# A change to a kernel

A Trainium2 kernel in Tile. Each change is traced through the code before it is run; then its result is given, and at the end why.

## The inputs

From the reference program:

~~~python
D_MODEL = 1024
BATCH = 1
SEQ = 512
DEPTH = 2
HEAD_DIM = 64
GRID_W = 64
BLOCK = 128
NA_HEADS = 8
NA_ROW_K = 8
NA_COL_K = 16
SW_Q_HEADS = 8
SW_KV_HEADS = 2
SW_WINDOW = 128
DIFF_HEADS = 4
N_BRANCH = 3
BRANCH_W = 512
D_FF = 2816
ROPE_THETA = 10000.0
EPS = 1e-6
NEG = -1e30
A_W = NA_HEADS * HEAD_DIM
B_QW = SW_Q_HEADS * HEAD_DIM
B_KVW = SW_KV_HEADS * HEAD_DIM
C_QKW = 2 * DIFF_HEADS * HEAD_DIM
C_VW = DIFF_HEADS * 2 * HEAD_DIM
SPLIT_SIZES = (A_W, A_W, A_W, B_QW, B_KVW, B_KVW, C_QKW, C_QKW, C_VW, N_BRANCH * D_MODEL)
IN_COLS = sum(SPLIT_SIZES)
kernel_name = "hybrid_natten_swa_diffattn_macaron_encoder"
_drawn_inputs = setup_inputs
def setup_inputs(seed: int = 0) -> dict:
    key = jax.random.key(seed)
    ks = jax.random.split(key, 24)
    L, D, F = DEPTH, D_MODEL, D_FF
    def nrm(k, shape, scale):
        return jax.random.normal(k, shape, jnp.float32) * scale
    def gain(k, n):
        return 1.0 + nrm(k, (L, n), 0.05)
    return {
        "x": nrm(ks[0], (BATCH, SEQ, D), 1.0),
        "ffn1_pre_g": gain(ks[1], D),
        "ffn1_w_gu": nrm(ks[2], (L, D, 2 * F), D ** -0.5),
        "ffn1_w_down": nrm(ks[3], (L, F, D), F ** -0.5),
        "ffn1_post_g": gain(ks[4], D),
        "mix_pre_g": gain(ks[5], D),
        "w_in": nrm(ks[6], (L, D, IN_COLS), D ** -0.5),
        "na_rpb": nrm(ks[7], (L, NA_HEADS, 2 * NA_ROW_K - 1, 2 * NA_COL_K - 1), 0.5),
        "sw_sink": nrm(ks[8], (L, SW_Q_HEADS), 1.0),
        "diff_lambda_q1": nrm(ks[9], (L, HEAD_DIM), 0.1),
        "diff_lambda_k1": nrm(ks[10], (L, HEAD_DIM), 0.1),
        "diff_lambda_q2": nrm(ks[11], (L, HEAD_DIM), 0.1),
        "diff_lambda_k2": nrm(ks[12], (L, HEAD_DIM), 0.1),
        "diff_subln_g": gain(ks[13], 2 * HEAD_DIM),
        "w_branch": nrm(ks[14], (L, N_BRANCH, BRANCH_W, D), BRANCH_W ** -0.5),
        "b_gate": nrm(ks[15], (L, N_BRANCH, D), 0.1),
        "w_out": nrm(ks[16], (L, D, D), D ** -0.5),
        "mix_post_g": gain(ks[17], D),
        "ffn2_pre_g": gain(ks[18], D),
        "ffn2_w_gu": nrm(ks[19], (L, D, 2 * F), D ** -0.5),
        "ffn2_w_down": nrm(ks[20], (L, F, D), F ** -0.5),
        "ffn2_post_g": gain(ks[21], D),
    }
def setup_inputs(seed=0):
    import zlib
    import numpy as np
    out = dict(_drawn_inputs(seed))
    spreads = {}
    factors = {'sw_sink': 8.0, 'diff_lambda_q1': 2.938, 'ffn2_post_g': 2.669}
    for name, (base, spread) in spreads.items():
        noise = np.random.default_rng([zlib.crc32(name.encode()), seed]).standard_normal(out[name].shape)
        drawn = base * np.exp(spread * noise) if base else spread * noise
        out[name] = __import__('jax').numpy.asarray(drawn.astype(out[name].dtype))
    for name, factor in factors.items():
        out[name] = (out[name] * factor).astype(out[name].dtype)
    return out
~~~

## The kernel

This version passes the check below.

~~~python
import math
from contextlib import ExitStack
import numpy as np
import concourse.bass as bass
import concourse.tile as tile
from concourse import mybir
from concourse._compat import with_exitstack
F32 = mybir.dt.float32
F32R = mybir.dt.float32r
AF = mybir.ActivationFunctionType
ALU = mybir.AluOpType
AX = mybir.AxisListType
P = 128
L = 2
D = 1024
KD = D // P
T = 512
NT = T // P
FF = 2816
KF = FF // P
HALVES = (slice(0, T // 2), slice(T // 2, T))
WHOLE = slice(0, T)
EPS = 1e-6
NEG = -1e30
WB = 8
FIRST = 4
TAIL_FF, TAIL_MIX = 1, 2
NBLOCKS = L * (
    2 * (2 * KF * KD + KF * KD + FIRST * KD + TAIL_FF * KF) + (54 + FIRST) * KD + 3 * 4 * KD + KD * KD + TAIL_MIX * KD
)
NTILES = NBLOCKS // WB
QA, KA, VA, QB, KB, VB, QC, KC, VC, GL = 0, 4, 8, 12, 16, 17, 18, 22, 26, 30
COLS = {}
NCOLS = 0
for _l in range(L):
    for _n, _w in (
        ("ffn1_pre_g", 8),
        ("ffn1_post_g", 8),
        ("mix_pre_g", 8),
        ("mix_post_g", 8),
        ("ffn2_pre_g", 8),
        ("ffn2_post_g", 8),
        ("b_gate", 24),
        ("diff_subln_g", 1),
    ):
        COLS[_n, _l] = NCOLS
        NCOLS += _w
ROWN = ("diff_lambda_q1", "diff_lambda_k1", "diff_lambda_q2", "diff_lambda_k2", "sw_sink")
ROWW = 4 * 64 + 8
RPBW = 80
CONSTW = 384 + 128
TABLEW = 512 + 512 + 512 + 384
def window(i):
    return max(0, i - 1), min(NT, i + 2)
def shape_constants():
    t = np.zeros((P, TABLEW), np.float32)
    d = np.arange(P) % 64
    inv = np.float32(10000.0) ** (-np.arange(0, 64, 2, dtype=np.float32) / np.float32(64))
    ang = np.arange(T, dtype=np.float32)[None, :] * inv[d % 32][:, None]
    t[:, 0:512] = np.cos(ang)
    t[:, 512:1024] = np.sin(ang) * np.where(d < 32, -1.0, 1.0)[:, None]
    at = 1024
    ci = np.arange(P) % 16
    for i, deltas in ((0, (0, 1)), (3, (-1, 0)), (1, (-1, 0, 1))):
        q = 16 * i + ci
        start = np.clip(q - 8, 0, 48)
        for dl in deltas:
            k = 16 * (i + dl) + ci
            ok = (k[None, :] >= start[:, None]) & (k[None, :] < start[:, None] + 16)
            t[:, at : at + P] = np.where(ok, 0.0, NEG)
            at += P
    c = np.zeros((P, CONSTW), np.float32)
    at = 0
    q = np.arange(P)[:, None]
    for dl in (-1, 0, 1):
        k = P * dl + np.arange(P)[None, :]
        c[:, at : at + P] = np.where(np.abs(q - k) <= 128, 0.0, NEG)
        at += P
    c[:, at : at + P] = np.eye(P)
    return t, c
@with_exitstack
def encoder_kernel(ctx: ExitStack, tc: tile.TileContext, order, xT, wts, cols, rows, rpb, consts, tables, out):
    nc = tc.nc
    PSUM = bass.MemoryType.PSUM
    cp = ctx.enter_context(tc.tile_pool(name="cp", bufs=1))
    sb = ctx.enter_context(tc.tile_pool(name="sb", bufs=1))
    ps = ctx.enter_context(tc.tile_pool(name="ps", bufs=1, space=PSUM))
    dr = ctx.enter_context(tc.tile_pool(name="dr", bufs=1, space=bass.MemoryType.DRAM))
    phase = [None]
    BUFS = {"h": 8, "x": 24, "t": 6, "r": 2, "wr": 3, "wh": 3, "wl": 3}
    ABUFS = {"f": {"a": 2 * KF}, "m": {"rr": 3, "tx": 6, "st": 16, "g": 10, "s": 8, "pt": 4}}
    PBUFS = {"mm": 3, "at": 4, "o": 1}
    def open_phase(kind):
        pool = ExitStack()
        phase[0] = (kind, pool.enter_context(tc.tile_pool(name=nm("ph"), bufs=1, reuse_waits="tile")))
        return pool
    serial = [0]
    def nm(s):
        serial[0] += 1
        return f"{s}{serial[0]}"
    def big(tag, dt=F32, shape=(P, T), name="v"):
        if tag in BUFS:
            return sb.tile(list(shape), dt, tag=tag, name=nm(name), bufs=BUFS[tag])
        kind, pool = phase[0]
        return pool.tile(list(shape), dt, tag=tag, name=nm(name), bufs=ABUFS[kind][tag])
    def small(tag, w=4, bufs=4):
        return sb.tile([P, w], F32, tag=tag, name=nm(tag), bufs=bufs)
    def bank(tag):
        return ps.tile([P, T], F32, tag=tag, name=nm(tag), bufs=PBUFS[tag])
    V, A, G, PE = nc.vector, nc.scalar, nc.gpsimd, nc.tensor
    def f(t):
        return t.bitcast(F32)
    cons = cp.tile([P, CONSTW], F32, tag="cons", name="cons")
    colt = cp.tile([P, NCOLS], F32, tag="colt", name="colt")
    rowt = cp.tile([P, L, ROWW], F32, tag="rowt", name="rowt")
    ones = cp.tile([P, P], F32, tag="ones", name="ones")
    half = cp.tile([P, NCOLS], F32, tag="half", name="half")
    nlam = cp.tile([P, L], F32, tag="nlam", name="nlam")
    nsink = cp.tile([P, L, 8], F32, tag="nsink", name="nsink")
    gsub = cp.tile([P, L], F32, tag="gsub", name="gsub")
    eps_t = cp.tile([P, 1], F32, tag="eps", name="eps_t")
    maskB = cons[:, 0:384]
    ident = cons[:, 384:512]
    h = [big("h", name="h") for _ in range(KD)]
    nc.scalar.dma_start(colt, cols)
    nc.scalar.dma_start(cons, consts)
    for hs in HALVES:
        for b in range(KD):
            nc.sync.dma_start(h[b][:, hs], xT[b * P : (b + 1) * P, hs])
    G.memset(ones, 1.0)
    G.memset(eps_t, EPS)
    V.tensor_scalar(out=half, in0=colt, scalar1=0.5, scalar2=None, op0=ALU.mult)
    def col(name, l, b=0, t=None):
        c = COLS[name, l] + b
        return (colt if t is None else t)[:, c : c + 1]
    state = {"raw": None, "tile": None}
    HB = WB // 2
    def wblk(name, l, r, c):
        n = len(order)
        if n % WB == 0:
            raw = sb.tile([P, WB, P], F32, tag="wr", name=nm("wr"), bufs=BUFS["wr"])
            nc.sync.dma_start(raw.rearrange("p a b -> p (a b)"), wts[n // WB])
            state["raw"] = raw
        if n % HB == 0:
            raw = state["raw"][:, n % WB : n % WB + HB, :]
            hi, lo = (
                sb.tile([P, HB, P], F32R, tag=t, name=nm(t), bufs=BUFS[t]) for t in ("wh", "wl")
            )
            A.activation(hi, raw, AF.Copy)
            V.tensor_tensor(out=lo, in0=raw, in1=f(hi), op=ALU.subtract)
            state["tile"] = (hi, lo)
        order.append((name, l, r, c))
        hi, lo = state["tile"]
        return hi[:, n % HB, :], lo[:, n % HB, :]
    def mm3(acc, w, x, start, stop):
        PE.matmul(acc, w[0], x[0], start=start, stop=False)
        PE.matmul(acc, w[0], x[1], start=False, stop=False)
        PE.matmul(acc, w[1], x[0], start=False, stop=stop)
    def dense(blocks, X, tags=("mm",), cs=WHOLE, accs=None):
        accs = accs or [bank(tags[i % len(tags)]) for i in range(len(blocks))]
        n = len(X)
        for k in range(n):
            x = X[k][0][:, cs], X[k][1][:, cs]
            for acc, (name, l, r0, c) in zip(accs, blocks):
                mm3(acc[:, cs], wblk(name, l, r0 + k, c), x, k == 0, k == n - 1)
        return accs
    def dense1(name, l, c, X, r0=0, tag="mm"):
        return dense([(name, l, r0, c)], X, (tag,))[0]
    def split(src, tag="a", scale=None, shape=(P, T)):
        hi = big(tag, F32R, shape, name="hi")
        lo = big(tag, F32R, shape, name="lo")
        if scale is None:
            A.activation(hi, src, AF.Copy)
            V.tensor_tensor(out=lo, in0=src, in1=f(hi), op=ALU.subtract)
        else:
            A.activation(hi, src, AF.Copy, scale=scale)
            V.scalar_tensor_tensor(out=lo, in0=src, scalar=scale, in1=f(hi), op0=ALU.mult, op1=ALU.subtract)
        return hi, lo
    def inv_rms(parts, n, nt, extra=None):
        tot = bank("at")
        for t in range(nt):
            c = slice(t * P, (t + 1) * P)
            for i, sq in enumerate(parts):
                PE.matmul(tot[:, t : t + 1], sq[:, c], ones[:, 0:1], start=i == 0, stop=i == len(parts) - 1)
        ms, r = small("ms"), small("rs")
        if extra is None:
            V.tensor_scalar(out=ms[:, :nt], in0=tot[:, :nt], scalar1=1.0 / n, scalar2=EPS, op0=ALU.mult, op1=ALU.add)
        else:
            V.scalar_tensor_tensor(
                out=ms[:, :nt], in0=tot[:, :nt], scalar=1.0 / n, in1=extra, op0=ALU.mult, op1=ALU.add
            )
        A.activation(r[:, :nt], ms[:, :nt], AF.Sqrt)
        V.reciprocal(out=r[:, :nt], in_=r[:, :nt])
        dg = big("t", name="dg")
        for t in range(nt):
            V.tensor_scalar(
                out=dg[:, t * P : (t + 1) * P], in0=ident, scalar1=r[:, t : t + 1], scalar2=None, op0=ALU.mult
            )
        rep = bank("at")
        PE.matmul(rep[:, : nt * P], ones, dg[:, : nt * P], start=True, stop=True)
        return rep[:, : nt * P], ms
    class Squares:
        def __init__(self):
            self.acc, self.last, self.seen = None, [None, None], []
        def add(self, src, cs=WHOLE, last=False):
            if not last and cs not in self.seen and WHOLE not in self.seen:
                if self.acc is None:
                    self.acc = big("t", name="ss")
                self.seen.append(cs)
                A.activation(self.acc[:, cs], src, AF.Square)
                return
            sq = big("t", name="sq")
            A.activation(sq[:, cs], src, AF.Square)
            if last:
                for i, hs in enumerate(HALVES):
                    if cs == WHOLE or cs == hs:
                        self.last[i] = sq
            else:
                G.tensor_tensor(out=self.acc[:, cs], in0=self.acc[:, cs], in1=sq[:, cs], op=ALU.add)
    def begin(update, gcol, first, X):
        s = Squares()
        accs = None
        for i, hs in enumerate(HALVES):
            update(i)
            for b in range(KD):
                hi, lo = X[b]
                A.activation(hi[:, hs], h[b][:, hs], AF.Copy, scale=gcol(b))
                V.scalar_tensor_tensor(
                    out=lo[:, hs], in0=h[b][:, hs], scalar=gcol(b), in1=f(hi)[:, hs], op0=ALU.mult, op1=ALU.subtract
                )
            for b in range(KD):
                s.add(h[b][:, hs], hs, last=b == KD - 1)
            accs = dense(first, X, ("mm", "at"), hs, accs)
        return accs, s
    def finish_rms(s, want_e2):
        sq = big("t", name="sq")
        for hs, q in zip(HALVES, s.last):
            G.tensor_tensor(out=sq[:, hs], in0=s.acc[:, hs], in1=q[:, hs], op=ALU.add)
        rep, ms = inv_rms([sq], D, NT)
        rB = big("r", name="rB")
        V.tensor_copy(rB, rep)
        e2 = None
        if want_e2:
            e2 = small("e2", NT, 2)
            V.tensor_scalar(out=e2, in0=ms, scalar1=EPS, scalar2=None, op0=ALU.mult)
        return rB, e2
    def fresh():
        return [(big("x", F32R, name="hi"), big("x", F32R, name="lo")) for _ in range(KD)]
    def end(name, l, X, group, tail, gcol, e2):
        y = [big("x", name="y") for _ in range(KD)]
        s = Squares()
        def take(b, acc, cs):
            V.tensor_scalar(out=y[b][:, cs], in0=acc[:, cs], scalar1=gcol(b), scalar2=None, op0=ALU.mult)
            s.add(acc[:, cs], cs, last=b == KD - 1)
        for m in range(0, KD - tail, group):
            n = min(group, KD - tail - m)
            for b, acc in enumerate(dense([(name, l, 0, m + i) for i in range(n)], X, ("mm", "at"))):
                take(m + b, acc, WHOLE)
        def scales(i):
            hs = HALVES[i]
            extra = e2[:, 2 * i : 2 * i + 2] if e2 is not None else None
            return inv_rms([s.acc[:, hs], s.last[i][:, hs]], D, 2, extra)[0]
        def part(i):
            for m in range(KD - tail, KD):
                acc = dense([(name, l, 0, m)], X, ("mm",) if m % 2 else ("at",), HALVES[i])[0]
                take(m, acc, HALVES[i])
        part(0)
        reps = [scales(0)]
        part(1)
        def update(i):
            hs = HALVES[i]
            if i == 1:
                reps.append(scales(1))
            for b in range(KD):
                V.tensor_tensor(out=y[b][:, hs], in0=y[b][:, hs], in1=reps[i], op=ALU.mult)
                G.tensor_tensor(out=h[b][:, hs], in0=h[b][:, hs], in1=y[b][:, hs], op=ALU.add)
        return update
    def ffn(l, which, update):
        gu, dn = f"ffn{which}_w_gu", f"ffn{which}_w_down"
        X = fresh()
        firsts = [(gu, l, 0, 0), (gu, l, 0, 1), (gu, l, 0, KF), (gu, l, 0, KF + 1)]
        (g0, g1, u0, u1), s = begin(update, lambda b: col(f"ffn{which}_pre_g", l, b), firsts, X)
        rB, e2 = finish_rms(s, True)
        act = []
        def finish(pg, pu):
            t = big("t", name="t")
            V.tensor_tensor(out=t, in0=pg, in1=rB, op=ALU.mult)
            A.activation(t, t, AF.Silu)
            V.tensor_tensor(out=t, in0=t, in1=pu, op=ALU.mult)
            act.append(split(t, "a"))
        finish(g0, u0)
        finish(g1, u1)
        for m in range(2, KF):
            finish(dense1(gu, l, m, X), dense1(gu, l, KF + m, X, tag="at"))
        return end(dn, l, act, 2, TAIL_FF, lambda b: col(f"ffn{which}_post_g", l, b, half), e2)
    def perm(ap):
        return ap.rearrange("p (r j c) -> p j r c", r=8, j=4)
    def natural(ap):
        return ap.rearrange("p (j r c) -> p j r c", r=8, j=4)
    def stacks(x, both):
        hi, lo = split(x, "tx")
        res = []
        for s in range(2):
            own = slice(64 * s, 64 * s + 64)
            st = big("st", F32R, name="st")
            nc.sync.dma_start(f(st)[0:64], f(hi)[own])
            nc.sync.dma_start(f(st)[64:128], f(lo)[own])
            sw = None
            if both:
                sw = big("st", F32R, name="sw")
                nc.sync.dma_start(f(sw)[0:64], f(lo)[own])
                nc.sync.dma_start(f(sw)[64:128], f(hi)[own])
            res.append((st, sw))
        return res
    def turn(x, heads):
        tp = bank("at")
        for b in range(NT):
            PE.transpose(tp[:, b * P : (b + 1) * P], x[:, b * P : (b + 1) * P], ident)
        if heads == 2:
            v = [big("st", F32R, (P, 2, 2, P), name="v") for _ in range(2)]
            for g in range(2):
                src = tp[:, g * 256 : g * 256 + 256].rearrange("p (b h d) -> p b h d", b=2, h=2)
                vv = v[g].rearrange("p b h (e d) -> p b h e d", e=2)
                A.activation(vv[:, :, :, 0, :], src, AF.Copy)
                V.tensor_tensor(out=vv[:, :, :, 1, :], in0=src, in1=f(v[g]).rearrange("p b h (e d) -> p b h e d", e=2)[:, :, :, 0, :], op=ALU.subtract)
            return lambda j, s: v[j // 2][:, j % 2, s, :]
        return split(tp, "st")
    def softmax_pv(sq, sk, vof, bias, scale, sink, odst, oview):
        ss, nmx = [], small("nmx")
        for i in range(NT):
            j0, j1 = window(i)
            n = (j1 - j0) * P
            sp = bank("at")[:, :n]
            qs = sq[0][:, i * P : (i + 1) * P]
            PE.matmul(sp, qs, sk[0][:, j0 * P : j1 * P], start=True, stop=False)
            PE.matmul(sp, qs, sk[1][:, j0 * P : j1 * P], start=False, stop=True)
            s = big("s", shape=(P, 3 * P), name="s")[:, :n]
            V.tensor_tensor_reduce(
                out=s, in0=sp, in1=bias(i), scale=-1.0, scalar=3e38, op0=ALU.add, op1=ALU.min,
                accum_out=nmx[:, i : i + 1],
            )
            ss.append(s)
        if sink is not None:
            V.tensor_scalar(out=nmx, in0=nmx, scalar1=scale, scalar2=sink[1], op0=ALU.mult, op1=ALU.min)
        l = small("l")
        for i in range(NT):
            A.activation(ss[i], ss[i], AF.Exp, scale=-scale, bias=nmx[:, i : i + 1], accum_out=l[:, i : i + 1])
        if sink is not None:
            es = small("es")
            A.activation(es, nmx, AF.Exp, bias=sink[0])
            V.tensor_tensor(out=l, in0=l, in1=es, op=ALU.add)
        V.reciprocal(out=l, in_=l)
        for i in range(NT):
            V.tensor_scalar(out=ss[i], in0=ss[i], scalar1=l[:, i : i + 1], scalar2=None, op0=ALU.mult)
        op = bank("o")
        for j in range(NT):
            i0, i1 = window(j)
            n = (i1 - i0) * P
            tp = bank("at")[:, :n]
            for i in range(i0, i1):
                c = (j - window(i)[0]) * P
                PE.transpose(tp[:, (i - i0) * P : (i - i0 + 1) * P], ss[i][:, c : c + P], ident)
            hi, lo = split(tp, "pt", shape=(P, n))
            o = op[:, i0 * P : i1 * P]
            PE.matmul(o, vof(j), hi, start=j == 0, stop=False, skip_group_check=True)
            PE.matmul(o, vof(j), lo, start=False, stop=j == NT - 1, skip_group_check=True)
        t = big("t", shape=(64, T), name="ot")
        A.activation(t, op[64:128, :], AF.Copy)
        V.tensor_tensor(out=odst, in0=oview(op[0:64, :]), in1=oview(t), op=ALU.add)
    def rope(acc, cosR, sinR):
        raw = big("tx", name="raw")
        A.activation(raw, acc, AF.Copy)
        sh = big("tx", name="sh")
        for q in range(4):
            o = q ^ 1
            nc.sync.dma_start(sh[32 * q : 32 * q + 32], raw[32 * o : 32 * o + 32])
        x = big("tx", name="x")
        V.tensor_tensor(out=x, in0=acc, in1=cosR, op=ALU.mult)
        G.tensor_tensor(out=sh, in0=sh, in1=sinR, op=ALU.mult)
        V.tensor_tensor(out=x, in0=x, in1=sh, op=ALU.add)
        return x
    def mixer(l, update):
        w = "w_in"
        X = fresh()
        firsts = [(w, l, 0, QA), (w, l, 0, QA + 1), (w, l, 0, KA), (w, l, 0, KA + 1)]
        (q0, q1, k0, k1), s = begin(update, lambda b: col("mix_pre_g", l, b), firsts, X)
        rB, _ = finish_rms(s, False)
        kept = [dr.tile([P, T], F32, tag="kept", name=nm("kept"), bufs=KD) for _ in range(KD)]
        for b in range(KD):
            nc.sync.dma_start(kept[b], h[b])
        rB8 = big("rr", name="rB8")
        cosR = big("rr", name="cosR")
        sinR = big("rr", name="sinR")
        G.tensor_scalar(out=rB8, in0=rB, scalar1=0.125, scalar2=None, op0=ALU.mult)
        masks = {}
        for dst, c0, tag in ((cosR, 0, "tx"), (sinR, 512, "tx")):
            tab = big(tag, name="tab")
            nc.sync.dma_start(tab, tables[:, c0 : c0 + T])
            G.tensor_tensor(out=dst, in0=tab, in1=rB, op=ALU.mult)
        for c0, n in ((0, 512), (512, 384)):
            m = big("g", name="mask")
            nc.sync.dma_start(m[:, :n], tables[:, 1024 + c0 : 1024 + c0 + n])
            for b in range(0, n, P):
                masks[(c0 + b) // P] = m[:, b:]
        def biases(hd):
            raw = big("g", shape=(P, 8, 48), name="braw")
            for r in range(8):
                src = bass.AP(rpb.tensor, ((l * 8 + hd) * 15 + 7 - r) * RPBW, [[1, 16], [RPBW, 8], [1, 48]])
                nc.sync.dma_start(raw[16 * r : 16 * r + 16], src)
            edge = big("g", name="bedge")
            mid = big("g", shape=(P, 3 * P), name="bmid")
            def put(dst, m0, d0, nd):
                src = raw[:, :, 0:48]
                (ps0, pn), _, _ = src.ap
                V.tensor_tensor(
                    out=dst.rearrange("p (d r c) -> p d r c", r=8, c=16),
                    in0=bass.AP(src.tensor, src.offset + 47 - 16 * d0, [[ps0, pn], [-16, nd], [48, 8], [-1, 16]]),
                    in1=masks[m0][:, : nd * P].rearrange("p (d r c) -> p d r c", r=8, c=16),
                    op=ALU.add,
                )
            put(edge[:, 0:256], 0, 1, 2)
            put(edge[:, 256:512], 2, 0, 2)
            put(mid, 4, 0, 3)
            return lambda i: edge[:, 0:256] if i == 0 else edge[:, 256:512] if i == NT - 1 else mid
        def scaled(acc, r, p):
            x = big("tx", name="x")
            if p:
                V.tensor_tensor(out=natural(x), in0=perm(acc), in1=perm(r), op=ALU.mult)
            else:
                V.tensor_tensor(out=x, in0=acc, in1=r, op=ALU.mult)
            return x
        OT = {}
        def qkv_a(q, k, v):
            sq, sk = stacks(scaled(q, rB8, True), False), stacks(scaled(k, rB, True), True)
            return sq, sk, turn(scaled(v, rB, True), 2)
        def attn_a(p, sq, sk, vof):
            o = big("t", name="o")
            for s in range(2):
                softmax_pv(
                    sq[s], sk[s], lambda j, s=s: vof(j, s), biases(2 * p + s), 1.0, None,
                    perm(o[64 * s : 64 * s + 64, :]), natural,
                )
            OT["a", p] = split(o, "h")
        def bias_b(i):
            return maskB[:, P:] if i == 0 else maskB[:, : 2 * P] if i == NT - 1 else maskB
        def attn_b(p, sq, skb, vofb):
            o = big("t", name="o")
            for s in range(2):
                hd = 2 * p + s
                kv = hd // 4
                softmax_pv(
                    sq[s], skb[kv], lambda j, kv=kv: vofb(j, kv), bias_b, 0.125,
                    (rowt[:, l, 256 + hd : 257 + hd], nsink[:, l, hd : hd + 1]),
                    o[64 * s : 64 * s + 64, :], lambda ap: ap,
                )
            OT["b", p] = split(o, "x")
        oc, totc = [], []
        def attn_c(sq, sk, v):
            vh, vl = v
            aa = []
            for i in range(NT):
                pm = []
                lc = small("lc", 2)
                nm2 = small("nm2", 2)
                for s in range(2):
                    sp = bank("at")
                    qs = sq[s][0][:, i * P : (i + 1) * P]
                    PE.matmul(sp, qs, sk[s][0], start=True, stop=False)
                    PE.matmul(sp, qs, sk[s][1], start=False, stop=True)
                    V.tensor_reduce(out=nm2[:, s : s + 1], in_=sp, axis=AX.X, op=ALU.max)
                    V.tensor_scalar(
                        out=nm2[:, s : s + 1], in0=nm2[:, s : s + 1], scalar1=-0.125, scalar2=None, op0=ALU.mult
                    )
                    e = big("s", name="e")
                    A.activation(
                        e, sp, AF.Exp, scale=0.125, bias=nm2[:, s : s + 1], accum_out=lc[:, s : s + 1]
                    )
                    pm.append(e)
                V.reciprocal(out=lc, in_=lc)
                V.tensor_scalar(
                    out=pm[1], in0=pm[1], scalar1=lc[:, 1:2], scalar2=nlam[:, l : l + 1], op0=ALU.mult, op1=ALU.mult
                )
                V.scalar_tensor_tensor(
                    out=pm[0], in0=pm[0], scalar=lc[:, 0:1], in1=pm[1], op0=ALU.mult, op1=ALU.add
                )
                aa.append(pm[0])
            op = bank("o")
            for j in range(NT):
                tp = bank("at")
                for i in range(NT):
                    PE.transpose(tp[:, i * P : (i + 1) * P], aa[i][:, j * P : (j + 1) * P], ident)
                hi, lo = split(tp, "pt")
                js = slice(j * P, (j + 1) * P)
                PE.matmul(op, vh[:, js], hi, start=j == 0, stop=False)
                PE.matmul(op, vh[:, js], lo, start=False, stop=False)
                PE.matmul(op, vl[:, js], hi, start=False, stop=j == NT - 1)
            o = big("h", name="oc")
            V.tensor_copy(o, op)
            oc.append(o)
            sqt = big("t", name="sqt")
            A.activation(sqt, op, AF.Square)
            tot = bank("at")
            for t in range(NT):
                PE.matmul(tot[:, t : t + 1], sqt[:, t * P : (t + 1) * P], ones[:, 0:1], start=True, stop=True)
            ms = small("msc")
            V.tensor_scalar(out=ms, in0=tot[:, :NT], scalar1=1.0 / P, scalar2=EPS, op0=ALU.mult, op1=ALU.add)
            totc.append(ms)
        gate, merged = {}, [None] * KD
        def gates(n, *ms):
            for m in ms:
                pg = dense1(w, l, GL + n * KD + m, X)
                t = big("g", name="gate")
                V.tensor_tensor(out=t, in0=pg, in1=rB, op=ALU.mult)
                A.activation(t, t, AF.Tanh, scale=0.5, bias=col("b_gate", l, n * KD + m, half))
                gate[n, m] = t
        def combine(n, key, *ms):
            for m in ms:
                py = dense1("w_branch", l, m, [OT[key, k] for k in range(4)], r0=n * 4)
                t = gate.pop((n, m))
                V.scalar_tensor_tensor(out=t, in0=t, scalar=1.0, in1=py, op0=ALU.add, op1=ALU.mult)
                if n == 0:
                    merged[m] = t
                else:
                    G.tensor_tensor(out=merged[m], in0=merged[m], in1=t, op=ALU.add)
        def unit(n, key, *ms):
            for m in ms:
                gates(n, m)
                combine(n, key, m)
        def qkv_b(c):
            return stacks(rope(dense1(w, l, c, X), cosR, sinR), c == KB)
        def qkv_c(hd):
            sq = stacks(rope(dense1(w, l, QC + hd, X), cosR, sinR), False)
            sk = stacks(rope(dense1(w, l, KC + hd, X), cosR, sinR), True)
            return sq, sk, turn(scaled(dense1(w, l, VC + hd, X), rB, False), 1)
        a0 = qkv_a(q0, k0, dense1(w, l, VA, X))
        a1 = qkv_a(q1, k1, dense1(w, l, VA + 1, X))
        attn_a(0, *a0)
        a2 = qkv_a(*[dense1(w, l, c + 2, X) for c in (QA, KA, VA)])
        attn_a(1, *a1)
        a3 = qkv_a(*[dense1(w, l, c + 3, X) for c in (QA, KA, VA)])
        attn_a(2, *a2)
        skb = qkv_b(KB)
        vofb = turn(scaled(dense1(w, l, VB, X), rB, False), 2)
        b0 = qkv_b(QB)
        attn_a(3, *a3)
        b1 = qkv_b(QB + 1)
        attn_b(0, b0, skb, vofb)
        unit(0, "a", 0, 1)
        b2 = qkv_b(QB + 2)
        unit(0, "a", 2, 3)
        attn_b(1, b1, skb, vofb)
        unit(0, "a", 4, 5)
        b3 = qkv_b(QB + 3)
        unit(0, "a", 6, 7)
        attn_b(2, b2, skb, vofb)
        c0 = qkv_c(0)
        attn_b(3, b3, skb, vofb)
        c1 = qkv_c(1)
        attn_c(*c0)
        unit(1, "b", 0, 1, 2)
        c2 = qkv_c(2)
        attn_c(*c1)
        unit(1, "b", 3, 4, 5)
        c3 = qkv_c(3)
        attn_c(*c2)
        unit(1, "b", 6, 7)
        attn_c(*c3)
        gates(2, 0, 1, 2)
        for hd in range(4):
            A.activation(totc[hd], totc[hd], AF.Sqrt)
            V.reciprocal(out=totc[hd], in_=totc[hd])
            dg = big("t", name="dg")
            for t in range(NT):
                V.tensor_scalar(
                    out=dg[:, t * P : (t + 1) * P], in0=ident, scalar1=totc[hd][:, t : t + 1], scalar2=None, op0=ALU.mult
                )
            rep = bank("at")
            PE.matmul(rep, ones, dg, start=True, stop=True)
            V.scalar_tensor_tensor(
                out=oc[hd], in0=oc[hd], scalar=gsub[:, l : l + 1], in1=rep, op0=ALU.mult, op1=ALU.mult
            )
            OT["c", hd] = split(oc[hd], "x")
        combine(2, "c", 0, 1, 2)
        unit(2, "c", *range(3, KD))
        for b in range(KD):
            h[b] = big("h", name="h")
            nc.sync.dma_start(h[b], kept[b])
        M = [split(merged[m], "st", 0.5) for m in range(KD)]
        return end("w_out", l, M, 3, TAIL_MIX, lambda b: col("mix_post_g", l, b), None)
    def prepare():
        nc.sync.dma_start(rowt.rearrange("p a b -> p (a b)"), rows.partition_broadcast(P))
        for l in range(L):
            lam_init = 0.8 - 0.6 * math.exp(-0.3 * l)
            e = small("lam", 2, 2)
            for i in range(2):
                pr = small("lampr", 64, 2)
                V.tensor_tensor(out=pr, in0=rowt[:, l, 128 * i : 128 * i + 64], in1=rowt[:, l, 128 * i + 64 : 128 * i + 128], op=ALU.mult)
                V.tensor_reduce(out=e[:, i : i + 1], in_=pr, axis=AX.X, op=ALU.add)
            A.activation(e, e, AF.Exp)
            V.tensor_tensor(out=nlam[:, l : l + 1], in0=e[:, 1:2], in1=e[:, 0:1], op=ALU.subtract)
            V.tensor_scalar(out=nlam[:, l : l + 1], in0=nlam[:, l : l + 1], scalar1=-lam_init, scalar2=None, op0=ALU.add)
            V.tensor_scalar(out=nsink[:, l, :], in0=rowt[:, l, 256:264], scalar1=-1.0, scalar2=None, op0=ALU.mult)
            V.tensor_scalar(
                out=gsub[:, l : l + 1], in0=col("diff_subln_g", l), scalar1=1.0 - lam_init, scalar2=None, op0=ALU.mult
            )
    def update(i):
        pass
    for l in range(L):
        with open_phase("f"):
            update = ffn(l, 1, update)
        if l == 0:
            prepare()
        with open_phase("m"):
            update = mixer(l, update)
        with open_phase("f"):
            update = ffn(l, 2, update)
    for i, hs in enumerate(HALVES):
        update(i)
        for b in range(KD):
            nc.sync.dma_start(out[b * P : (b + 1) * P, hs], h[b][:, hs])
    assert len(order) == NBLOCKS, (len(order), NBLOCKS)
def build(order):
    import concourse.bacc as bacc
    nc = bacc.Bacc("TRN2", target_bir_lowering=False, num_devices=1)
    shapes = {
        "xT": (D, T),
        "wts": (NTILES, P, WB * P),
        "cols": (P, NCOLS),
        "rows": (L * ROWW,),
        "rpb": (L * 8 * 15 * RPBW,),
        "consts": (P, CONSTW),
        "tables": (P, TABLEW),
    }
    args = [nc.dram_tensor(f"in_{n}_dram", s, F32, kind="ExternalInput").ap() for n, s in shapes.items()]
    args.append(nc.dram_tensor("out_0_dram", (D, T), F32, kind="ExternalOutput").ap())
    with tile.TileContext(nc) as tc:
        encoder_kernel(tc, order, *args)
    return nc
def layout(order, inputs):
    a = {n: np.asarray(v) for n, v in inputs.items()}
    wts = np.empty((NTILES, P, WB, P), np.float32)
    for i, (name, l, r, c) in enumerate(order):
        m = a[name][l]
        m = m.reshape(-1, m.shape[-1])
        wts[i // WB, :, i % WB, :] = m[r * P : (r + 1) * P, c * P : (c + 1) * P]
    cols = np.empty((P, NCOLS), np.float32)
    for (n, l), c in COLS.items():
        v = a[n][l].reshape(-1, P)
        cols[:, c : c + len(v)] = v.T
    rows = np.concatenate([a[n][l].reshape(-1) for l in range(L) for n in ROWN])
    rpb = np.zeros((L, 8, 15, RPBW), np.float32)
    rpb[..., 16 : 16 + 31] = a["na_rpb"][..., ::-1]
    tables, consts = shape_constants()
    return {
        "in_xT_dram": np.ascontiguousarray(a["x"].reshape(T, D).T),
        "in_wts_dram": wts.reshape(NTILES, P, WB * P),
        "in_cols_dram": cols,
        "in_rows_dram": np.ascontiguousarray(rows),
        "in_rpb_dram": rpb.reshape(-1),
        "in_consts_dram": consts,
        "in_tables_dram": tables,
    }
def kernel(**inputs):
    from concourse.bass_utils import run_bass_kernel_spmd
    order = []
    nc = build(order)
    r = run_bass_kernel_spmd(nc, [layout(order, inputs)], core_ids=[0])
    return np.ascontiguousarray(r.results[0]["out_0_dram"].T).reshape(1, T, D)
~~~

## The check

Each version is built for the chip and then run in the instruction-level simulator with its race detector on. The run must end, and the outputs must be finite and agree with the reference within bounds. A version can fail by a data race, a semaphore race, a deadlock, NaN or inf, wrong values, a read of memory that it has not written, or a refusal by the build. The simulator fills memory that was never written with NaN and refuses most reads of bytes that still belong to an earlier tile. Tile gives a tile its slot at its first write; tiles of one tag take their slots in the order in which the code first writes them, while other ready work may be reordered; a deadlock over slots is found when the kernel is built.

## Change 1, to the kernel above

~~~diff
--- before.py
+++ after.py
@@ -23,10 +23,9 @@
 EPS = 1e-6
 NEG = -1e30
 WB = 8
-FIRST = 4
 TAIL_FF, TAIL_MIX = 1, 2
 NBLOCKS = L * (
-    2 * (2 * KF * KD + KF * KD + FIRST * KD + TAIL_FF * KF) + (54 + FIRST) * KD + 3 * 4 * KD + KD * KD + TAIL_MIX * KD
+    2 * (2 * KF * KD + KF * KD + TAIL_FF * KF) + 54 * KD + 3 * 4 * KD + KD * KD + TAIL_MIX * KD
 )
 NTILES = NBLOCKS // WB
 QA, KA, VA, QB, KB, VB, QC, KC, VC, GL = 0, 4, 8, 12, 16, 17, 18, 22, 26, 30
@@ -87,8 +86,8 @@
     ps = ctx.enter_context(tc.tile_pool(name="ps", bufs=1, space=PSUM))
     dr = ctx.enter_context(tc.tile_pool(name="dr", bufs=1, space=bass.MemoryType.DRAM))
     phase = [None]
-    BUFS = {"h": 8, "x": 24, "t": 6, "r": 2, "wr": 3, "wh": 3, "wl": 3}
-    ABUFS = {"f": {"a": 2 * KF}, "m": {"rr": 3, "tx": 6, "st": 16, "g": 10, "s": 8, "pt": 4}}
+    BUFS = {"h": 8, "x": 24, "t": 6, "r": 2, "wr": 3, "wh": 4, "wl": 4}
+    ABUFS = {"f": {"a": 2 * KF}, "m": {"rr": 3, "tx": 5, "st": 16, "g": 10, "s": 2, "pt": 4}}
     PBUFS = {"mm": 3, "at": 4, "o": 1}
     def open_phase(kind):
         pool = ExitStack()
@@ -156,14 +155,17 @@
         PE.matmul(acc, w[0], x[0], start=start, stop=False)
         PE.matmul(acc, w[0], x[1], start=False, stop=False)
         PE.matmul(acc, w[1], x[0], start=False, stop=stop)
-    def dense(blocks, X, tags=("mm",), cs=WHOLE, accs=None):
+    def dense(blocks, X, tags=("mm",), cs=WHOLE, accs=None, ws=None):
         accs = accs or [bank(tags[i % len(tags)]) for i in range(len(blocks))]
         n = len(X)
+        kept = []
         for k in range(n):
             x = X[k][0][:, cs], X[k][1][:, cs]
-            for acc, (name, l, r0, c) in zip(accs, blocks):
-                mm3(acc[:, cs], wblk(name, l, r0 + k, c), x, k == 0, k == n - 1)
-        return accs
+            for i, (acc, (name, l, r0, c)) in enumerate(zip(accs, blocks)):
+                w = ws[k * len(blocks) + i] if ws else wblk(name, l, r0 + k, c)
+                kept.append(w)
+                mm3(acc[:, cs], w, x, k == 0, k == n - 1)
+        return (accs, kept) if cs == HALVES[0] else accs
     def dense1(name, l, c, X, r0=0, tag="mm"):
         return dense([(name, l, r0, c)], X, (tag,))[0]
     def split(src, tag="a", scale=None, shape=(P, T)):
@@ -200,7 +202,8 @@
         PE.matmul(rep[:, : nt * P], ones, dg[:, : nt * P], start=True, stop=True)
         return rep[:, : nt * P], ms
     class Squares:
-        def __init__(self):
+        def __init__(self, eng):
+            self.eng = eng
             self.acc, self.last, self.seen = None, [None, None], []
         def add(self, src, cs=WHOLE, last=False):
             if not last and cs not in self.seen and WHOLE not in self.seen:
@@ -216,39 +219,40 @@
                     if cs == WHOLE or cs == hs:
                         self.last[i] = sq
             else:
-                G.tensor_tensor(out=self.acc[:, cs], in0=self.acc[:, cs], in1=sq[:, cs], op=ALU.add)
+                self.eng.tensor_tensor(out=self.acc[:, cs], in0=self.acc[:, cs], in1=sq[:, cs], op=ALU.add)
     def begin(update, gcol, first, X):
-        s = Squares()
-        accs = None
+        s = Squares(V)
+        accs = ws = None
         for i, hs in enumerate(HALVES):
-            update(i)
             for b in range(KD):
+                update(i, b)
                 hi, lo = X[b]
                 A.activation(hi[:, hs], h[b][:, hs], AF.Copy, scale=gcol(b))
                 V.scalar_tensor_tensor(
                     out=lo[:, hs], in0=h[b][:, hs], scalar=gcol(b), in1=f(hi)[:, hs], op0=ALU.mult, op1=ALU.subtract
                 )
+            if i == 0:
+                update(1, None)
+                accs, ws = dense(first, X, ("mm", "at"), hs)
+            else:
+                dense(first, X, (), hs, accs, ws)
             for b in range(KD):
                 s.add(h[b][:, hs], hs, last=b == KD - 1)
-            accs = dense(first, X, ("mm", "at"), hs, accs)
         return accs, s
     def finish_rms(s, want_e2):
-        sq = big("t", name="sq")
-        for hs, q in zip(HALVES, s.last):
-            G.tensor_tensor(out=sq[:, hs], in0=s.acc[:, hs], in1=q[:, hs], op=ALU.add)
-        rep, ms = inv_rms([sq], D, NT)
         rB = big("r", name="rB")
-        V.tensor_copy(rB, rep)
-        e2 = None
-        if want_e2:
-            e2 = small("e2", NT, 2)
-            V.tensor_scalar(out=e2, in0=ms, scalar1=EPS, scalar2=None, op0=ALU.mult)
+        e2 = small("e2", NT, 2) if want_e2 else None
+        for i, hs in enumerate(HALVES):
+            rep, ms = inv_rms([s.acc[:, hs], s.last[i][:, hs]], D, 2)
+            V.tensor_copy(rB[:, hs], rep)
+            if want_e2:
+                V.tensor_scalar(out=e2[:, 2 * i : 2 * i + 2], in0=ms[:, :2], scalar1=EPS, scalar2=None, op0=ALU.mult)
         return rB, e2
     def fresh():
         return [(big("x", F32R, name="hi"), big("x", F32R, name="lo")) for _ in range(KD)]
     def end(name, l, X, group, tail, gcol, e2):
         y = [big("x", name="y") for _ in range(KD)]
-        s = Squares()
+        s = Squares(G)
         def take(b, acc, cs):
             V.tensor_scalar(out=y[b][:, cs], in0=acc[:, cs], scalar1=gcol(b), scalar2=None, op0=ALU.mult)
             s.add(acc[:, cs], cs, last=b == KD - 1)
@@ -262,24 +266,25 @@
             return inv_rms([s.acc[:, hs], s.last[i][:, hs]], D, 2, extra)[0]
         def part(i):
             for m in range(KD - tail, KD):
-                acc = dense([(name, l, 0, m)], X, ("mm",) if m % 2 else ("at",), HALVES[i])[0]
+                acc = dense([(name, l, 0, m)], X, ("mm",) if m % 2 else ("at",), HALVES[i])
+                acc = acc[0][0] if i == 0 else acc[0]
                 take(m, acc, HALVES[i])
         part(0)
         reps = [scales(0)]
         part(1)
-        def update(i):
+        def update(i, b):
             hs = HALVES[i]
-            if i == 1:
+            if b is None:
                 reps.append(scales(1))
-            for b in range(KD):
-                V.tensor_tensor(out=y[b][:, hs], in0=y[b][:, hs], in1=reps[i], op=ALU.mult)
-                G.tensor_tensor(out=h[b][:, hs], in0=h[b][:, hs], in1=y[b][:, hs], op=ALU.add)
+                return
+            V.tensor_tensor(out=y[b][:, hs], in0=y[b][:, hs], in1=reps[i], op=ALU.mult)
+            G.tensor_tensor(out=h[b][:, hs], in0=h[b][:, hs], in1=y[b][:, hs], op=ALU.add)
         return update
     def ffn(l, which, update):
         gu, dn = f"ffn{which}_w_gu", f"ffn{which}_w_down"
         X = fresh()
-        firsts = [(gu, l, 0, 0), (gu, l, 0, 1), (gu, l, 0, KF), (gu, l, 0, KF + 1)]
-        (g0, g1, u0, u1), s = begin(update, lambda b: col(f"ffn{which}_pre_g", l, b), firsts, X)
+        firsts = [(gu, l, 0, 0), (gu, l, 0, KF)]
+        (g0, u0), s = begin(update, lambda b: col(f"ffn{which}_pre_g", l, b), firsts, X)
         rB, e2 = finish_rms(s, True)
         act = []
         def finish(pg, pu):
@@ -289,8 +294,7 @@
             V.tensor_tensor(out=t, in0=t, in1=pu, op=ALU.mult)
             act.append(split(t, "a"))
         finish(g0, u0)
-        finish(g1, u1)
-        for m in range(2, KF):
+        for m in range(1, KF):
             finish(dense1(gu, l, m, X), dense1(gu, l, KF + m, X, tag="at"))
         return end(dn, l, act, 2, TAIL_FF, lambda b: col(f"ffn{which}_post_g", l, b, half), e2)
     def perm(ap):
@@ -327,6 +331,7 @@
         return split(tp, "st")
     def softmax_pv(sq, sk, vof, bias, scale, sink, odst, oview):
         ss, nmx = [], small("nmx")
+        sall, at = big("s", shape=(P, NT * T), name="s"), 0
         for i in range(NT):
             j0, j1 = window(i)
             n = (j1 - j0) * P
@@ -334,7 +339,8 @@
             qs = sq[0][:, i * P : (i + 1) * P]
             PE.matmul(sp, qs, sk[0][:, j0 * P : j1 * P], start=True, stop=False)
             PE.matmul(sp, qs, sk[1][:, j0 * P : j1 * P], start=False, stop=True)
-            s = big("s", shape=(P, 3 * P), name="s")[:, :n]
+            s = sall[:, at : at + n]
+            at += n
             V.tensor_tensor_reduce(
                 out=s, in0=sp, in1=bias(i), scale=-1.0, scalar=3e38, op0=ALU.add, op1=ALU.min,
                 accum_out=nmx[:, i : i + 1],
@@ -382,8 +388,8 @@
     def mixer(l, update):
         w = "w_in"
         X = fresh()
-        firsts = [(w, l, 0, QA), (w, l, 0, QA + 1), (w, l, 0, KA), (w, l, 0, KA + 1)]
-        (q0, q1, k0, k1), s = begin(update, lambda b: col("mix_pre_g", l, b), firsts, X)
+        firsts = [(w, l, 0, QA), (w, l, 0, KA)]
+        (q0, k0), s = begin(update, lambda b: col("mix_pre_g", l, b), firsts, X)
         rB, _ = finish_rms(s, False)
         kept = [dr.tile([P, T], F32, tag="kept", name=nm("kept"), bufs=KD) for _ in range(KD)]
         for b in range(KD):
@@ -458,6 +464,7 @@
         def attn_c(sq, sk, v):
             vh, vl = v
             aa = []
+            sall = big("s", shape=(P, NT * T), name="s")
             for i in range(NT):
                 pm = []
                 lc = small("lc", 2)
@@ -471,7 +478,7 @@
                     V.tensor_scalar(
                         out=nm2[:, s : s + 1], in0=nm2[:, s : s + 1], scalar1=-0.125, scalar2=None, op0=ALU.mult
                     )
-                    e = big("s", name="e")
+                    e = big("tx", name="e") if s else sall[:, i * T : (i + 1) * T]
                     A.activation(
                         e, sp, AF.Exp, scale=0.125, bias=nm2[:, s : s + 1], accum_out=lc[:, s : s + 1]
                     )
@@ -533,7 +540,7 @@
             sk = stacks(rope(dense1(w, l, KC + hd, X), cosR, sinR), True)
             return sq, sk, turn(scaled(dense1(w, l, VC + hd, X), rB, False), 1)
         a0 = qkv_a(q0, k0, dense1(w, l, VA, X))
-        a1 = qkv_a(q1, k1, dense1(w, l, VA + 1, X))
+        a1 = qkv_a(*[dense1(w, l, c + 1, X) for c in (QA, KA, VA)])
         attn_a(0, *a0)
         a2 = qkv_a(*[dense1(w, l, c + 2, X) for c in (QA, KA, VA)])
         attn_a(1, *a1)
@@ -603,7 +610,7 @@
             V.tensor_scalar(
                 out=gsub[:, l : l + 1], in0=col("diff_subln_g", l), scalar1=1.0 - lam_init, scalar2=None, op0=ALU.mult
             )
-    def update(i):
+    def update(i, b):
         pass
     for l in range(L):
         with open_phase("f"):
@@ -614,9 +621,10 @@
             update = mixer(l, update)
         with open_phase("f"):
             update = ffn(l, 2, update)
+    update(1, None)
     for i, hs in enumerate(HALVES):
-        update(i)
         for b in range(KD):
+            update(i, b)
             nc.sync.dma_start(out[b * P : (b + 1) * P, hs], h[b][:, hs])
     assert len(order) == NBLOCKS, (len(order), NBLOCKS)
 def build(order):
~~~

### Trace

1. The diff, hunk by hunk.
   - Constants: `FIRST` goes, and `NBLOCKS` loses its terms.
   - Pools: `wh`/`wl` 3→4, `tx` 6→5, `s` 8→2 (larger tiles).
   - `dense`: takes `ws`, keeps the weight views, and returns a pair when `cs == HALVES[0]`.
   - `Squares`: the adding engine becomes a parameter.
   - `begin`: two first blocks instead of four, `update(i, b)` per block, squares after the matmuls, and the second half reuses `ws`.
   - `finish_rms`: works by halves, without the Pool sum.
   - `end`: `part` unpacks the pair; `update` takes `b`, with `None` meaning the second scales.
   - `ffn` and `mixer`: firsts are one gate/up pair and one Q/K pair.
   - `softmax_pv` and `attn_c`: one `sall` of (P, 2048) each; the second `e` of `attn_c` moves to `tx`.
   - Tail: `update(1, None)` before the output loop.

2. Does the block count still agree?
   - One ffn: `begin` calls `wblk` 2·8 = 16 times, in the first half only. The loop `range(1, KF)` adds 21·16 = 336, giving 352. `end` runs m = 0, 2, 4 in pairs and m = 6 alone, so 7·22 = 154. `part(0)` and `part(1)` pass no `ws`, so each draws 22. The sum is 550.
   - The formula gives 352+176+22 = 550.
   - Mixer: 432+96+64+16 = 608.
   - Per layer 2·550+608 = 1708; twice that is 3416 = 427·8. The assert and `NTILES` hold.

3. Space in phase "m", since it is near the limit.
   - `cp` with 32-byte padding: 2048+608+2112+512+608+32+64+32+32 = 6048.
   - `sb` large tags: h 16384, x 49152, t 12288, r 4096, wr 12288, wh 8192, wl 8192 = 110592.
   - Small tags: eight of 4·32 = 1024, e2 64, lam 64, lampr 512 = 1664.
   - Phase: rr 6144, tx 10240, st 32768, g 20480, s 16384, pt 8192 = 94208.
   - The total is 212512 bytes. The Trainium skill's SBUF page leaves about 208 KiB after the scratch, so only about 300 bytes remain. Phase "f" has 90112 in place of 94208. It fits on this count.

4. The return values.
   - `dense(first, X, ("mm", "at"), hs)` with `hs = slice(0, 256)` returns `(accs, kept)`, which `begin` unpacks.
   - `part(0)` receives the pair and takes `acc[0][0]`; `part(1)` receives a list and takes `acc[0]`.
   - With `cs=WHOLE`, `slice(0, 512)` differs from `HALVES[0]`, so a list returns.
   - In the second half `accs` is nonempty, so `tags=()` is never indexed.
   - The index `ws[k * 2 + i]` matches the append order k-major, i-minor. The weights are the right ones.

5. How long do the kept weights live? `kept` holds views of the `wh`/`wl` tiles, each of `HB` = 4 blocks, created on `if n % HB == 0`. The question is whether 16 blocks always occupy four tiles.
   - Layer 0 ffn1 begins at n = 0: blocks 0–3, 4–7, 8–11, 12–15. Four tiles, four slots. The second half reads all four, then they are freed. This closes for that call.
   - Mixer of layer 0 begins at n = 550. 550 mod 4 = 2, so its 16 blocks are 550…565. The tiles are 548–551 (the last two ffn1 blocks and the first two here), 552–555, 556–559, 560–563 and 564–567. That is five tiles against `"wh": 4, "wl": 4`.

6. Is the fifth write really blocked?
   - The first half with k = 0 reads blocks 550 and 551, in tile 548–551. The k = 7 trip needs 564 and 565; n = 564 is divisible by 4, so `A.activation(hi, raw, AF.Copy)` first-writes a fifth `wh` tile and the subtraction a fifth `wl`.
   - The slot to be taken is that of tile 548–551. It is released only after all its accessors, including the second-half `mm3` at k = 0, which reads `ws[0]` and `ws[1]` from it.
   - The next slots, 552–555 and so on, also have second-half readers, so no other slot frees earlier.

7. Could the second-half k = 0 matmuls go ahead of the first half's k = 7?
   - Both halves of one acc write the same bank: `mm3(acc[:, cs], …)` with columns 0–255, then 256–511.
   - The second half at k = 0 issues `start=True`. By the Trainium skill's PSUM page, a first matmul clears the written-bits of the whole 2 KiB bank. It may therefore not precede the unfinished first-half group, or the later accumulations would overwrite. Tile keeps two TensorE accesses of one bank in queue order, so the second group stands behind the first group's k = 7.
   - That gives a cycle: first-half k = 7 needs the fifth `wh` tile; that tile needs the slot of 548–551; the slot needs second-half k = 0; second-half k = 0 needs first-half k = 7.
   - `wr` does not matter here: a raw tile is released after its split. More ready work elsewhere cannot break the cycle.

8. The remaining places, briefly.
   - `softmax_pv`: widths 256+384+384+256 = 1280 ≤ 2048, written before each read; `s` has two slots and each call holds one.
   - `attn_c`: `sall` takes 4·512 = 2048; the second `e` in `tx` dies at the `scalar_tensor_tensor` of the same trip.
   - `finish_rms`: `s.last[i]` is set in each half since b = 7 is last, and `s.acc` is written over both halves by the first Square of each. `ms` columns 0–1 are written before `e2` reads them.
   - `update(1, None)` appends `reps[1]` after `part(1)` has filled its sums, before any `update(1, b)`.
   - The initial `update` accepts both arguments.
   - The V add on `acc` has SBUF operands only, which is legal.

9. Weighing. Values, operands and space close on the printed lines. The kept weights do not: the mixer's first call starts two blocks into a weight tile, needs five tiles live in four slots, and its second pass is the only thing that can free the first. This is certain on every schedule, and the build is forecast to find the slot deadlock in the layer 0 mixer.

Verdict before the run: it deadlocks (chance of passing: 4 in 100).

### Result

The version deadlocked.

~~~text
DeadlockException: Deadlock detected!
Tile wh577_3059 (needed by I-3061, InstActivation from kernel.py::148) is waiting for a slot of tag 'wh' of pool 'sb' (bufs=4); all of that tag's slots are held by wh536_2894, wh570_3009, wh572_3025, wh575_3043.
Tile wr649_3375 (needed by I-3376, InstDMACopy from kernel.py::141) is waiting for a slot of tag 'wr' of pool 'sb' (bufs=3); all of that tag's slots are held by wr574_3041, wr621_3262, wr643_3340.
Tile bmid788_3897 (needed by I-3900, InstTensorTensor from kernel.py::421) is waiting for a slot of tag 'g' of pool 'ph545' (bufs=10); all of that tag's slots are held by bedge678_3491, bedge702_3575, bedge763_3812, bedge787_3896, bmid679_3492, bmid703_3576, bmid764_3813, braw786_3887, mask618_3251, mask619_3253.
If the tiles on a line above must be live at the same time, raise bufs= for their tag or give some of them another tag.
  line 674, in kernel: nc = build(order)
  line 644, in build: with tile.TileContext(nc) as tc:
~~~

## Trying a fix

Steps 5 to 7 found it: wh577 is the tile of blocks 564–567; wh536, wh570, wh572 and wh575 hold 548–563 for the second pass. A repair must supply five slots each in wh and wl; taking one wr slot pays the 4096 bytes.

~~~diff
--- before.py
+++ after.py
@@ -87,5 +87,5 @@
     dr = ctx.enter_context(tc.tile_pool(name="dr", bufs=1, space=bass.MemoryType.DRAM))
     phase = [None]
-    BUFS = {"h": 8, "x": 24, "t": 6, "r": 2, "wr": 3, "wh": 4, "wl": 4}
+    BUFS = {"h": 8, "x": 24, "t": 6, "r": 2, "wr": 2, "wh": 5, "wl": 5}
     ABUFS = {"f": {"a": 2 * KF}, "m": {"rr": 3, "tx": 5, "st": 16, "g": 10, "s": 2, "pt": 4}}
     PBUFS = {"mm": 3, "at": 4, "o": 1}
~~~

Sixteen blocks touch at most five tiles at any offset, so the first pass can finish before any kept tile is freed. Two more 2048-byte slots equal the 4096-byte raw slot given up, leaving the total at 212512. Two raw slots suffice because each is freed by its own two splits. The narrow space margin and a second slot cycle hidden behind the first are the remaining risks. Chance of passing: 86 in 100.

The patched version passed the check.

The run bears out five slots in each of `wh` and `wl`, and shows that the 212512 bytes fit and that two raw slots suffice for the build; the patched version was not run on a chip. The patch cures the fault and gives up one `wr` slot of weight prefetch. "A repair must supply five slots" is too strong: `TAIL_FF` = 2 makes an ffn 572 = 143·4 blocks, and the mixer's 608 are 152·4, so every first pass would start at offset 0 and four would do (untried).

## Why change 1 failed

The rule that decides the case: when a second pass can start only after the first has ended, the tiles kept for it must not exceed their tag's `bufs` at any offset at which the first pass can start. It comes from `if n % HB == 0`, which opens tiles by the running block count and not by the call, and from `ws`, which keeps their views into the second half. Before the change each half drew fresh weights through `wblk`, so no weights were kept from one pass for the next.

On a chip. The build stops while the instructions are being ordered, so no program exists and nothing reaches a chip.

The trace in hindsight. Steps 5 to 7 decided the case, and they hold. The stop fell in the layer 0 mixer, as forecast. The message names the slots' holders but not the second-half readers; that link rests on step 7's bank and queue order, and the patched version's pass agrees with it. The `wr` and `g` lines of the message needed no slots of their own: the build passed with fewer `wr` slots and the same `g`. That pass also bears out step 3's conclusion that the pools fit and the points of step 8.

To carry over. When a change keeps views of grouped tiles for a second pass, count the tiles at the worst offset within a group at which the first pass can start, not only at offset 0, and compare that with the tag's `bufs`.
